# A change to a kernel

A Trainium2 kernel in raw Bass. Each change is traced through the code before it is run; then its result is given, and at the end why.

## The inputs

From the reference program:

~~~python
D_MODEL = 1024
BATCH = 1
SEQ = 256
DEPTH = 1
DEC_BATCH = 8
DEC_SEQ = 4
PAST_LEN = 2048
PAGE_SIZE = 128
N_META = 16
RW_WIDTH = D_MODEL // 2
RW_HEAD_DIM = 64
RW_HEADS = RW_WIDTH // RW_HEAD_DIM
RW_DECAY_LORA = 64
RW_AAA_LORA = 64
RW_GATE_LORA = 128
RW_GN_EPS = RW_HEAD_DIM * 1e-5
GDN_WIDTH = D_MODEL // 2
GDN_HEAD_DIM = 128
GDN_HEADS = GDN_WIDTH // GDN_HEAD_DIM
GDN_CONV = 4
GDN_CHUNK = 64
GDN_CONV_CH = 3 * GDN_WIDTH
N_GROUPS = 4
EXPERTS_PER_GROUP = 8
N_EXPERTS = N_GROUPS * EXPERTS_PER_GROUP
EXPERT_FF = 512
TOP_K_IN_GROUP = 2
RMS_EPS = 1e-6
RW_SIZES = (RW_WIDTH, RW_WIDTH, RW_WIDTH, RW_DECAY_LORA, RW_AAA_LORA, RW_GATE_LORA)
RW_COLS = sum(RW_SIZES)
GDN_COLS = 4 * GDN_WIDTH + 2 * GDN_HEADS
IN_COLS = RW_COLS + GDN_COLS + 2 * D_MODEL
kernel_name = 'hybrid_rwkv7_gdn_hmoe_step'
~~~

The reference program's inputs, by name, type and shape:

~~~text
x_prompt: float32 [1, 256, 1024]
x_sample: float32 [8, 4, 1024]
state_shift: float32 [1, 8, 1024]
state_wkv: float32 [1, 8, 8, 64, 64]
state_conv: float32 [1, 8, 3, 1536]
state_gdn: float32 [1, 8, 4, 128, 128]
meta_tokens: float32 [16, 1024]
norm1_w: float32 [1, 1024]
w_in: float32 [1, 1024, 5896]
mu_shift: float32 [1, 1792]
rw_w0: float32 [1, 512]
rw_w2: float32 [1, 64, 512]
rw_a0: float32 [1, 512]
rw_a2: float32 [1, 64, 512]
rw_g2: float32 [1, 128, 512]
rw_k_k: float32 [1, 512]
rw_k_a: float32 [1, 512]
rw_r_k: float32 [1, 8, 64]
rw_lnx_w: float32 [1, 512]
rw_lnx_b: float32 [1, 512]
gdn_conv_w: float32 [1, 4, 1536]
gdn_A_log: float32 [1, 4]
gdn_dt_bias: float32 [1, 4]
gdn_norm_w: float32 [1, 128]
w_oA: float32 [1, 512, 1024]
w_oB: float32 [1, 512, 1024]
w_o: float32 [1, 1024, 1024]
norm2_w: float32 [1, 1024]
router_g: float32 [1, 1024, 4]
router_g_b: float32 [1, 4]
router_e: float32 [1, 1024, 32]
router_e_b: float32 [1, 32]
moe_w_gate: float32 [1, 32, 1024, 512]
moe_w_up: float32 [1, 32, 1024, 512]
moe_w_down: float32 [1, 32, 512, 1024]
norm_f_w: float32 [1024]
~~~

## The kernel

This version passes the check below. Parts that the changes do not touch are left out, as marked.

~~~python
from contextlib import ExitStack
import numpy as np
import concourse.bass as bass
from concourse import mybir
F32 = mybir.dt.float32
I32 = mybir.dt.int32
ACT = mybir.ActivationFunctionType
ALU = mybir.AluOpType
AX = mybir.AxisListType
P = 128
D = 1024
KD = D // P
NSEQ, TSEQ, META, SEQ = 8, 4, 16, 256
C = 64
COL_META, COL_S, COL_P = 16, 32, 64
N = COL_P + SEQ
NC = N // C
M = N - COL_S
RW_T, QKV_T, Z_T = 14, 12, 4
IN_T = RW_T + QKV_T + Z_T
HR, HG = 8, 4
# ... lines 22 to 28 stand in the diff
XC = 7 * NSEQ + 3 + META + SEQ
CONVN = XC - 3
class Cols:
    def __init__(self):
        self.at, self.width = {}, 0
    def add(self, name, n):
        self.at[name] = (self.width, self.width + n)
        self.width += n
CST = Cols()
# ... lines 38 to 43 left out
PAR = Cols()
# ... lines 45 to 49 left out
def constants():
# ... lines 51 to 55 left out
    same = (i[:, None] // C == i[None] // C).astype(np.float32)
# ... lines 57 to 64 left out
    spread = np.broadcast_to((h[:, None, None] == h[None, :, None]), (8, 8, P))
# ... lines 66 to 72 left out
    incl = [g & (j[:, None] <= j[None]) for g in together]
# ... lines 74 to 95 left out
def build(nc, dram):
    ctx = ExitStack()
    with ctx:
# ... lines 99 to 102 left out
        cst = sb("cst", CST.width)
        par = sb("par", PAR.width)
        def K(name):
            return cst[:, CST.at[name][0]:CST.at[name][1]]
        def W(name):
            return par[:, PAR.at[name][0]:PAR.at[name][1]]
        def spread(ap, n):
            return ap.unsqueeze(len(ap.shape)).to_broadcast([*ap.shape, n])
        def over(ap, n):
            return ap.unsqueeze(1).to_broadcast([ap.shape[0], n, *ap.shape[1:]])
        xT = sb("xT", KD, N)
        yA = sb("yA", T4, M)
        yB = sb("yB", T4, M)
        rs = sb("rs", N)
# ... lines 117 to 152 left out
        BK = r.take(T4, NC, 2, C)
        GM = r.take(NC, HR, P)
        SV = r.take(NC, HR * C)
        BKt = r.take(NC, T4, P)
# ... lines 157 to 164 left out
        C0r = r.take(T4, 2, C)
        SVm = [r.take(HR * C) for _ in range(2)]
        STr = r.take(T4, P)
# ... lines 168 to 173 left out
        SW = at(proj_at, NSEQ, T4, P)
# ... lines 175 to 179 left out
        Dincl = r.take(HG, N)
        Dstr = r.take(HG, N)
        GA = r.take(NC, HG, C)
        QKD = r.take(NC, HG, C)
        sqg = at(r.pos, 8, N)
        kdec = r.take(NC, HG, P)
        bV = r.take(NC, HG, P)
# ... lines 187 to 194 left out
        srow = r.take(N)
# ... lines 196 to 209 left out
        xt2 = r.take(KD, 3 * P)
# ... lines 211 to 216 left out
        gate = r.take(3, E2)
        member = r.take(3, E)
        slot = r.take(3, E2)
        flag_f = r.take(1)
        flag = r.take(1).bitcast(I32)
# ... lines 222 to 227 stand in the diff
        gsel = [r.take(M) for _ in range(2)]
        silu = [r.take(M) for _ in range(2)]
# ... lines 230 to 232 left out
        xtok = r.take(3, D)
# ... lines 234 to 245 left out
        bank = [ctx.enter_context(nc.psum_tensor(f"bank{i}", [P, 512], F32)) for i in range(8)]
        def bk(i, *shape):
            v = bank[i][:, 0:int(np.prod(shape))]
            if len(shape) > 1:
                names = "abcde"[:len(shape)]
                v = v.rearrange(f"p ({' '.join(names)}) -> p {' '.join(names)}", **dict(zip(names, shape)))
            return v
        S = {n: sem(n) for n in (
# ... lines 254 to 261 left out
            "svm", "sm_mm", "sm_sb", "gn_in", "gn_d", "yA",
            "xc_init", "xc_step", "xc_ready", "xc_used", "conv_step", "conv_done", "silu_done", "z_done",
            "ab_rows", "ab_lin", "g_rows", "g_cum", "g_exp", "g_kd", "g_bc", "g_bc_dve", "g_bc_act", "d_arg", "d_exp", "d_done", "cols_tr", "ecol", "ecol2",
# ... lines 265 to 271 stand in the diff
            "act_own", "dve_own", "moe_own", "ab_sb", "acc_init", "stores",
            "at_zero", "inv_out", "inv_at0", "inv_at1", "inv_t10", "inv_t11", "inv_t1s0", "inv_t1s1", "inv_t20", "inv_t21", "inv_upd0", "inv_upd1")}
        for dense_step, same_as in (("gsel", "sp_sel"), ("gb_mm", "sp_comb"), ("gu_mm", "sp_gate"), ("silu", "sp_silu"),
# ... lines 275 to 280 stand in the diff
        jobs_r = [(GM[0:C, c, :, 0:C], XTr[0:C, c], T4, LEVELS if c else 4, invA[q], invX[q], invT[q], invXT[q])
                  for q, c in ((0, 1), (1, 2), (0, 3), (1, 4), (0, 0))]
# ... lines 283 to 287 left out
        before = {}
# ... lines 289 to 308 left out
            def step(ins):
                count[0] += 1
                ins.then_inc(S[name], 1)
                eng.wait_ge(S[name], count[0])
            return step
        halves = [(0, slice(0, C)), (1, slice(C, P))]
        n_stores = 7
# ... lines 316 to 325 stand in the diff
                    sp.dma_start(w_ring[k], dram["w_in"][bass.ds(2 * i + k, 1)].rearrange("a p k c -> p (a k) c"))\
# ... lines 327 to 333 stand in the diff
            for par_, rows_ in halves:
                sp.dma_start(dram["wkv_s"][rows_], SW[rows_, :, :, par_ * C:par_ * C + C]).then_inc(S["stores"], 16)
            sp.wait_ge(S["ch_st_sb"], NC)
            for par_, rows_ in halves:
                sp.dma_start(dram["wkv_p"][rows_], STr[rows_, :, par_ * C:par_ * C + C]).then_inc(S["stores"], 16)
            sp.wait_ge(S["conv_done"], QKV_T)
            sp.wait_ge(S["xc_ready"], QKV_T)
            sp.dma_start(dram["conv_out"], conv_out).then_inc(S["stores"], 16)
            sp.wait_ge(S["stores"], 16 * 6)
            sp.wait_ge(S["yA"], 1)
            sp.sem_inc(S["rwkv_over"], 1)
            sp.dma_start(SW, dram["gdn_in"]).then_inc(S["ld_sw"], 16)
            sp.wait_ge(S["sm_sb"], 2 * NSEQ)
            sp.dma_start(dram["gdn_s"], SW).then_inc(S["stores"], 16)
            sp.wait_ge(S["ch_st_sb"], 2 * NC)
            sp.dma_start(dram["gdn_p"], Sg).then_inc(S["stores"], 16)
# ... lines 350 to 357 left out
            def load_pair(i, part):
                for k in range(2):
                    if part < 2:
                        src = dram["w_gu"][bass.ds(2 * i + k, 1), :, part].rearrange("a p k c -> p (a k) c")
                        dst = wgu[k][:, part]
                    else:
                        src = dram["w_dn"][bass.ds(2 * i + k, 1)].rearrange("a p k c -> p (a k) c")
                        dst = wdn[k]
                    sp.dma_start(dst, src).then_inc(S[parts[part][0]], 16)
            for k in range(2):
                load_out(k, k)
            for k in range(2):
                sp.dma_start(wf_ring[k], dram["w_o"][k]).then_inc(S[f"ld_wf{k}"], 16)
# ... lines 371 to 385 left out
            def load_by_experts():
                for ld, _ in parts:
                    sp.wait_ge(S[ld], 32)
                for k in range(2):
                    sp.sem_inc(S[f"ld_e{k}"], 16)
                    sp.sem_inc(S[f"ld_d{k}"], 16)
# ... lines 392 to 406 left out
            sp.dma_start(dram["y"], acc).then_inc(S["stores"], 16)
            sp.wait_ge(S["stores"], 16 * 9)
# ... lines 409 to 418 stand in the diff
                with pe.Fori(first, end) as i:
                    for s in range(2):
                        pe.wait_ge(S[f"ld_w{s}"], 16 * i + 16)
                        pe.wait_ge(S["psum_free"], 2 * i + s + 1)
                        for k in range(KD):
# ... lines 424 to 429 stand in the diff
                for k in range(KD):
                    last = mm(bank[b][rows_, 0:N], wab[:, k, lo:lo + 4], xnT[:, k, :], start=(k == 0), stop=(k == KD - 1))
                last.then_inc(S["ab_done"], 1)
            project_in(SEG[0], SEG[1])
            pe.wait_ge(S["ab_sb"], 2)
            pe.wait_ge(S["lora_in"], 2)
            for part in range(3):
                for t in range(T4):
                    if part:
                        pe.wait_ge(S["lora_out"], T4 * (part - 1) + t + 1)
                    lo = slice(t * P, t * P + P)
# ... lines 441 to 449 left out
            pe.wait_ge(S["head_sq"], 1)
            for t in range(T4):
                last = mm(bank[3][0:8, 0:N], sum_r[:, t, :], t2[:, t, :], start=(t == 0), stop=(t == T4 - 1))
            last.then_inc(S["head_sum"], 1)
            project_in(SEG[1], SEG[2])
            pe.wait_ge(S["head_inv"], 1)
            pe.wait_ge(S["lora_out"], 3 * T4)
            for t in range(T4):
                mm(bk(4 + t, N), spread_r[0:8, t, :], small_r[0:8, :], start=True, stop=True).then_inc(S["head_spread"], 1)
# ... lines 459 to 463 left out
            pe.wait_ge(S["z_dead"], 1)
            for c in range(NC):
                for p_, rows_ in halves:
                    n = 2 * c + p_
                    if n >= 4:
                        pe.wait_ge(S["gm_done"], n - 3)
                    for t in range(T4):
# ... lines 471 to 500 stand in the diff
                if b == NSEQ - 1:
                    last.then_inc(S["s0_mm"], 1)
# ... lines 503 to 529 left out
            pe.wait_ge(S["bt_sb"], NC)
            invert("r")
            pe.wait_ge(S["s0_sb"], 1)
            def sample_state(name, n):
# ... lines 534 to 537 left out
                for t in range(T4):
                    lo = slice(t * P, t * P + P)
# ... lines 540 to 581 left out
            for t in range(T4):
                mm(bk(4 + t, M), K("center"), ty[:, t, COL_S:], start=True, stop=True).then_inc(S["gn_d"], 1)
            pe.wait_ge(S["head_sq"], 2)
            for t in range(T4):
                last = mm(bank[3][0:8, 0:M], sum_r[:, t, :], gn_sqv[:, t, :], start=(t == 0), stop=(t == T4 - 1))
            last.then_inc(S["head_sum"], 1)
            pe.wait_ge(S["head_inv"], 2)
            for t in range(T4):
                mm(bk(4 + t, M), spread_r[0:8, t, :], small_r[0:8, 0:M], start=True, stop=True).then_inc(S["head_spread"], 1)
# ... lines 591 to 596 stand in the diff
                    pe.wait_ge(S["g_bc_dve"], 2 * h)
                    pe.wait_ge(S["g_bc_act"], h)
                mm(bank[4][0:C, 0:N], spread_g[0:4, h, 0:C], rows[0:4, :], start=True, stop=True).then_inc(S["g_bc"], 1)
                mm(bank[5][0:C, 0:N], spread_g[32:36, h, 0:C], rows[32:36, :], start=True, stop=True).then_inc(S["g_bc"], 1)
                mm(bk(6, N), spread_g[0:4, h, :], row_tmp[0:4, :], start=True, stop=True).then_inc(S["g_bc"], 1)
# ... lines 602 to 626 stand in the diff
                if c >= 2:
                    pe.wait_ge(S["ga_done"], c - 1)
# ... lines 629 to 633 left out
            pe.wait_ge(S["kv_sb"], 2 * NC)
# ... lines 635 to 665 left out
            pe.wait_ge(S["head_sq"], 4)
            for h in range(HG):
                last = mm(bank[0][0:8, 0:M], sum_g[:, h, :], sqg_o[:, h, :], start=(h == 0), stop=(h == HG - 1))
            last.then_inc(S["head_sum"], 1)
            pe.wait_ge(S["head_inv"], 4)
            pe.wait_ge(S["sm_sb"], 2 * NSEQ)
            for h in range(HG):
                mm(bk(4 + h, M), spread_g[0:8, h, :], srow[0:8, 0:M], start=True, stop=True).then_inc(S["head_spread"], 1)
# ... lines 674 to 694 left out
            for k in range(KD):
                last = mm(bk(7, M), K("ones"), acc[:, k, :], start=(k == 0), stop=(k == KD - 1))
# ... lines 697 to 707 stand in the diff
                    last = mm(bank[6][:, m * E:m * E + E], K("before" if q == m else "ones"), member[:, q, :],
                              start=(q == 0), stop=(q == m))
            for m in range(3):
                last = mm(bank[6][:, 3 * E:4 * E], K("ones"), member[:, m, :], start=(m == 0), stop=(m == 2))
            last.then_inc(S["rt_pos"], 1)
            def dense():
                pe.wait_ge(S["gate"], 1)
# ... lines 715 to 718 left out
                with pe.Fori(0, E // 2) as i:
                    for s in range(2):
                        e = 2 * i + s
                        pe.wait_ge(S["gsel"], e + 1)
                        mm(bk(6, M), K("ones")[0:E, :], gsel[s][0:E, :], start=True, stop=True).then_inc(S["gb_mm"], 1)
# ... lines 724 to 733 left out
                        for j in range(KD):
                            pe.wait_ge(S["acc"], KD * e + j + 1)
                            for k in range(4):
# ... lines 737 to 750 stand in the diff
                        for m in range(3):
                            last = mm(bank[2 + k // 4][:, k % 4 * P:k % 4 * P + P], xtok[:, m, k * P:k * P + P],
                                      sel[:, m].rearrange("p s c -> p (s c)"), start=(m == 0), stop=(m == 2))
                    last.then_inc(S["sp_gather"], 1)
                def project(b, n_k, rows, weights):
                    for k in range(n_k):
                        for s in range(2):
                            half = slice(s * CAP, s * CAP + CAP)
                            last = mm(bank[b][half, :], rows[:, k, half], weights(s, k), start=(k == 0), stop=(k == n_k - 1))
                    return last
                def hidden(i, first):
# ... lines 762 to 767 left out
                    if not first:
                        pe.wait_ge(S["selT"], i)
# ... lines 770 to 780 left out
                def combine(i):
                    pe.wait_ge(S["sp_ye"], i)
                    pe.wait_ge(S["selT"], i)
                    for j in range(KD):
                        pe.wait_ge(S["sp_acc"], KD * (i - 1) + j + 1)
                        mm(bk(6 + j % 2, M), ye[:, j * P:j * P + P], selT[:, 0:M], start=True, stop=True).then_inc(S["sp_comb"], 1)
# ... lines 787 to 820 left out
        def _(act):
            A = nc.scalar.activation
# ... lines 823 to 830 stand in the diff
            def evict(first, end):
                with act.Fori(first, end) as i:
                    for s in range(2):
                        act.wait_ge(S["proj_done"], 2 * i + s + 1)
                        A(proj[:, bass.ds(2 * i + s, 1), :], bk(s, 1, N), ACT.Copy).then_inc(S["psum_free"], 1)
            evict(0, SEG[0])
            act.wait_ge(S["ab_done"], 2)
            A(ab_raw[0:4, :], bank[2][0:4, 0:N], ACT.Copy).then_inc(S["ab_sb"], 1)
            A(ab_raw[32:36, :], bank[3][32:36, 0:N], ACT.Copy).then_inc(S["ab_sb"], 1)
# ... lines 840 to 843 left out
            for part, (dst, bias) in enumerate(((tL, "w0"), (ta, "a0"), (tg, None))):
                for t in range(T4):
                    act.wait_ge(S["lora_mm"], T4 * part + t + 1)
                    if bias:
                        ins = A(dst[:, t, :], bk(4 + t, N), ACT.Sigmoid, bias=W(bias)[:, t:t + 1])
# ... lines 849 to 855 stand in the diff
            act.wait_ge(S["exps"], 1)
# ... lines 857 to 869 stand in the diff
                A(dst[:, COL_S:COL_P].rearrange("p (b t) -> p b t", t=TSEQ),
                  cv[:, 0:7 * NSEQ].rearrange("p (b t) -> p b t", t=7)[:, :, 0:TSEQ], ACT.Silu)
                A(dst[:, COL_META:COL_S], cv[:, 56:56 + META], ACT.Silu)
# ... lines 873 to 908 left out
            act.wait_ge(S["sv_zero"], 3)
            act.sem_inc(S["s0_sb"], 1)
            for c in range(NC):
                act.wait_ge(S["ch_rhs"], c + 1)
                A(Rs[0:C, :], bank[0][0:C, :], ACT.Copy).then_inc(S["ch_rhs_sb"], 1)
                act.wait_ge(S["ch_sa"], c + 1)
                A(SV[0:C, c, :], bank[1][0:C, :], ACT.Copy).then_inc(S["ch_sa_sb"], 1)
                act.wait_ge(S["ch_y"], c + 1)
                A(ty[:, :, c * C:c * C + C], bk(3, T4, C), ACT.Copy).then_inc(S["ch_y_sb"], 1)
# ... lines 918 to 920 left out
            ins.then_inc(S["head_sq"], 1)
            act.wait_ge(S["head_sum"], 2)
            A(small_r[0:8, 0:M], bank[3][0:8, 0:M], ACT.Sqrt, bias=K("gn_eps")[0:8], scale=1.0 / C).then_inc(S["head_root"], 1)
            A(proj[:, RW_T + QKV_T:, :], proj[:, RW_T + QKV_T:, :], ACT.Silu).then_inc(S["z_done"], 1)
            act.wait_ge(S["rwkv_over"], 1)
            act.wait_ge(S["ab_rows"], 1)
            act.wait_ge(S["silu_done"], QKV_T + 2)
            A(sqg[:, 0:8, :], proj[:, RW_T:RW_T + 8, :], ACT.Square).then_inc(S["head_sq"], 1)
            A(rows[32:36, :], ab_raw[32:36, :], ACT.Sigmoid).then_inc(S["ab_lin"], 1)
            nc.scalar.preload_act_table_set("natural_log_exp_and_others")
            step(A(row_tmp[0:4, :], ab_raw[0:4, :], ACT.Abs, bias=W("dt_bias")[0:4]))
            step(A(row_tmp[0:4, :], row_tmp[0:4, :], ACT.Exp, scale=-1.0))
            step(A(row_tmp[0:4, :], row_tmp[0:4, :], ACT.Ln, bias=K("one")[0:4]))
# ... lines 934 to 939 stand in the diff
            act.wait_ge(S["cols_tr"], 1)
            tr = bank[7][0:C, 0:NC * 96].rearrange("p (c r) -> p c r", c=NC)
            step(A(cols[0:C, :, 0:96], tr, ACT.Copy))
            A(ecols[0:C, :, 0:4], tr[:, :, 0:4], ACT.Exp)
# ... lines 944 to 951 stand in the diff
            c0 = bk(6, HG, 2, C)
            step(A(C0g[:, :, 0, COL_S:], c0[:, :, 0, COL_S:], ACT.Copy))
            act.sem_inc(S["s0_k"], 1)
            act.wait_ge(S["sv_zero"], 5)
            act.sem_inc(S["s0_sb"], 1)
            for c in range(NC):
                act.wait_ge(S["ch_sa"], NC + c + 1)
                A(VNs[c > 0][0:C, :], bank[1][0:C, :], ACT.Copy).then_inc(S["ch_sa_sb"], 1)
                act.wait_ge(S["ch_y"], NC + c + 1)
                A(oT[:, :, c * C:c * C + C], bk(3, HG, C), ACT.Copy).then_inc(S["ch_y_sb"], 1)
            act.wait_ge(S["ch_y_sb"], 2 * NC)
            A(sqg_o, oT[:, :, COL_S:], ACT.Square).then_inc(S["head_sq"], 1)
            act.wait_ge(S["head_sum"], 4)
            A(srow[0:8, 0:M], bank[0][0:8, 0:M], ACT.Sqrt, bias=K("eps")[0:8], scale=1.0 / P).then_inc(S["head_root"], 1)
# ... lines 966 to 973 left out
            act.wait_ge(S["h_done"], KD)
# ... lines 975 to 986 stand in the diff
                    for s in range(2):
                        for f in range(4):
                            act.wait_ge(S["gu_mm"], 8 * i + 4 * s + f + 1)
# ... lines 990 to 998 stand in the diff
                        ins = A(xe[:, 4 * half:4 * half + 4, :].rearrange("p k c -> p (k c)"), bank[2 + half][:, :], ACT.Copy)
                    ins.then_inc(S["xe"], 1)
                def pair(i):
# ... lines 1002 to 1005 left out
                    A(hidT.rearrange("p k c -> p (k c)"), bank[0][:, :], ACT.Copy).then_inc(S["hidT"], 1)
                    act.wait_ge(S["sp_selT"], i + 1)
                    A(selT[:, :], bk(1, 3 * P), ACT.Copy).then_inc(S["selT"], 1)
# ... lines 1009 to 1023 left out
            A(xt2[:, :, 0:M], acc, ACT.Square).then_inc(S["rms_sq"], 1)
            act.wait_ge(S["rms_mm"], 3)
            A(rs[:, 0:M], bk(7, M), ACT.Sqrt, bias=K("eps"), scale=1.0 / D).then_inc(S["rms_root"], 1)
# ... lines 1027 to 1037 stand in the diff
                    seqs = xc[s][:, 0:7 * NSEQ].rearrange("p (b t) -> p b t", t=7)
                    src = proj[:, bass.ds(n + RW_T, 1), :]
                    src_s = src[:, :, COL_S:COL_P].rearrange("p a (b t) -> p (a b) t", t=TSEQ)
                    cps = [
# ... lines 1042 to 1046 left out
                        (out[:, bass.ds(n, 1), 24:27], src[:, :, N - 3:]),
                    ]
                    for d_, s_ in cps:
                        ins = nc.gpsimd.tensor_copy(d_, s_)
# ... lines 1051 to 1061 stand in the diff
            dve.sem_inc(S["xc_used"], 2)
# ... lines 1063 to 1069 stand in the diff
            for k in range(KD):
                last = STT(xnT[:, k, :], xT[:, k, :], W("norm1")[:, k:k + 1], rs[:, :], ALU.mult, ALU.mult)
# ... lines 1072 to 1076 left out
            dve.sem_inc(S["x_packed"], 1)
            step(V.memset(row_tmp[:, 0:1], 0.0))
            with dve.Fori(0, RW_T) as i:
                dve.wait_ge(S["psum_free"], i + 3)
# ... lines 1081 to 1083 left out
                TT(row_tmp[:, COL_S:COL_P:TSEQ], z[:, 0:NSEQ], z[:, COL_S:COL_P:TSEQ], ALU.subtract).then_inc(S["shift_step"], 1)
                TT(row_tmp[:, COL_P:COL_P + 1], z[:, COL_S - 1:COL_S], z[:, COL_P:COL_P + 1], ALU.subtract)\
                    .then_inc(S["shift_step"], 1)
                dve.wait_ge(S["shift_step"], 4 * i + 3)
# ... lines 1088 to 1093 stand in the diff
            dve.wait_ge(S["lora_out"], T4)
            step(TS(t1[:, :, :], tL[:, :, :], -float(np.exp(-0.5)), None, ALU.mult))
# ... lines 1096 to 1100 left out
            dve.wait_ge(S["head_root"], 1)
            V.reciprocal(small_r[0:8, :], small_r[0:8, :]).then_inc(S["head_inv"], 1)
            for t in range(T4):
                dve.wait_ge(S["head_spread"], t + 1)
# ... lines 1105 to 1122 left out
            TT(t2[:, :, :], t2[:, :, :], spread(W("r_k"), N), ALU.mult).then_inc(S["bonus_in"], 1)
# ... lines 1124 to 1127 left out
            dve.sem_inc(S["z_dead"], 1)
# ... lines 1129 to 1134 left out
            for x in range(2):
                TT(BK[:, :, 1:, x, :], BK[:, :, 1:, x, :], spread(PTs[:, :, 1:NC], C), ALU.mult)
                v = BK[:, :, 0, x, COL_S:].rearrange("p t (b s) -> p t b s", s=TSEQ)
                TT(v, v, spread(PTs[:, :, NC:], TSEQ), ALU.mult)
                v = BK[:, :, 0, x, COL_META:COL_S]
# ... lines 1140 to 1153 stand in the diff
                if j == 0:
                    dve.wait_ge(S["xc_ready"], n + 1)
                    dve.wait_ge(S["silu_done"], n + 1)
                    TS(acc_, x, w_, None, ALU.mult).then_inc(S["conv_step"], 1)
                elif j < 3:
                    dve.wait_ge(S["conv_step"], 3 * n + j)
                    STT(acc_, x, w_, acc_, ALU.mult, ALU.add).then_inc(S["conv_step"], 1)
                else:
                    dve.wait_ge(S["conv_step"], 3 * n + 3)
                    STT(acc_, x, w_, acc_, ALU.mult, ALU.add).then_inc(S["conv_done"], 1)
                    dve.wait_ge(S["conv_done"], n + 1)
                    dve.sem_inc(S["xc_used"], 1)
            low = K("low").rearrange("p (l c) -> p l c", l=LEVELS).bitcast(I32)
            up = K("up").rearrange("p (l c) -> p l c", l=LEVELS).bitcast(I32)
            def invert(name):
                n_conv, n_out = 0, 0 if name == "r" else len(jobs_r)
                for two in rounds(name):
# ... lines 1171 to 1173 left out
                    for slot, n_jobs, n_levels, (_, _, n, _, A_T, X, _, X_T) in two:
# ... lines 1175 to 1177 left out
                        V.copy_predicated(halved(X_T, n), over(up[:, 0, :], 2 * n), halved(A_T, n)).then_inc(S[f"inv_upd{slot}"], 1)
# ... lines 1179 to 1197 left out
            dve.wait_ge(S["psum_free"], IN_T + 2)
# ... lines 1199 to 1244 left out
            for t in range(T4):
                dve.wait_ge(S["gn_d"], t + 1)
                CP(ty[:, t, COL_S:], bk(4 + t, M)).then_inc(S["gn_in"], 1)
            dve.wait_ge(S["gn_in"], T4)
            dve.wait_ge(S["head_root"], 2)
            V.reciprocal(small_r[0:8, 0:M], small_r[0:8, 0:M]).then_inc(S["head_inv"], 1)
            for t in range(T4):
                dve.wait_ge(S["head_spread"], T4 + t + 1)
# ... lines 1253 to 1257 left out
            TT(yA[:, :, :], y, tg[:, :, :], ALU.mult).then_inc(S["yA"], 1)
            dve.wait_ge(S["rwkv_over"], 1)
            step(V.memset(rows, 0.0))
            dve.sem_inc(S["ab_rows"], 1)
# ... lines 1262 to 1265 left out
            V.tensor_tensor_scan(rows[0:4, :], K("carry")[0:4], srow[0:4, :], 0.0, ALU.mult, ALU.add).then_inc(S["g_cum"], 1)
# ... lines 1267 to 1272 left out
            step(TT(rows[64:68, COL_S:COL_P].rearrange("p (b s) -> p b s", s=TSEQ),
                    g[:, COL_S + TSEQ - 1:COL_P:TSEQ].unsqueeze(2).to_broadcast([4, NSEQ, TSEQ]),
                    g[:, COL_S:COL_P].rearrange("p (b s) -> p b s", s=TSEQ), ALU.subtract))
# ... lines 1276 to 1281 stand in the diff
                TT(Dstr[0:C, h, :], K("strict")[0:C], bank[5][0:C, 0:N], ALU.mult).then_inc(S["g_bc_dve"], 1)
            dve.wait_ge(S["ecol"], 1)
            dve.wait_ge(S["g_bc_dve"], 2 * HG)
            for h in range(HG):
                v = Dincl[0:C, h, :].rearrange("p (c s) -> p c s", s=C)
                last = TT(v, v, spread(cols[0:C, :, h], C), ALU.subtract)
# ... lines 1288 to 1303 stand in the diff
                    ins = TT(KQ[:, t - 4, :, 0, :], src, ps, ALU.mult)
                ins.then_inc(S["kq_done"], 1)
            dve.wait_ge(S["kq_done"], 8)
# ... lines 1307 to 1311 left out
            for c in range(NC):
                for w_ in range(2):
# ... lines 1314 to 1320 stand in the diff
                TT(GA[0:C, c], ps[:, :, 0, :], Dstr[0:C, :, c * C:c * C + C], ALU.mult)
                TT(QKD[0:C, c], ps[:, :, 1, :], Dincl[0:C, :, c * C:c * C + C], ALU.mult).then_inc(S["ga_done"], 1)
            V.memset(C0g[:, :, :, 0:COL_S], 0.0).then_inc(S["sv_zero"], 1)
# ... lines 1324 to 1326 left out
            TT(C0g[:, :, 1, COL_S:], bk(6, HG, 2, C)[:, :, 1, COL_S:], eGb[:, :, COL_S:COL_P], ALU.mult).then_inc(S["sv_zero"], 1)
# ... lines 1328 to 1332 left out
            def sample_g(n):
                b, lo = n - 1, COL_S + TSEQ * n - 1
                step(TT(SW[:, b], SW[:, b], eGb[:, :, lo:lo + 1].to_broadcast([P, HG, P]), ALU.mult))
                dve.wait_ge(S["sm_mm"], NSEQ + 1 + n + 1)
                TT(SW[:, b], SW[:, b], bk(4 + n % 2, HG, P), ALU.add).then_inc(S["sm_sb"], 1)
            for c in range(NC):
                dve.wait_ge(S["ch_rhs"], NC + c + 1)
                step(TT(Rg[0:C], bk(0, HG, P)[0:C], spread(cols[0:C, c, 96:100], P), ALU.mult))
                TT(Rg[0:C], Rg[0:C], bV[0:C, c], ALU.add).then_inc(S["ch_rhs_sb"], 1)
# ... lines 1342 to 1357 left out
                lo = c * C + C - 1
                step(TT(Sg, Sg, eGb[:, :, lo:lo + 1].to_broadcast([P, HG, P]), ALU.mult))
                TT(Sg, Sg, bk(2, HG, P), ALU.add).then_inc(S["ch_st_sb"], 1)
            dve.wait_ge(S["head_root"], 4)
            V.reciprocal(srow[0:8, 0:M], srow[0:8, 0:M]).then_inc(S["head_inv"], 1)
            dve.wait_ge(S["z_done"], 1)
            for h in range(HG):
                dve.wait_ge(S["head_spread"], 2 * T4 + 8 + h + 1)
# ... lines 1366 to 1415 left out
            dve.sem_inc(S["rt_sum"], 1)
# ... lines 1417 to 1524 left out
def kernel(**inputs):
# ... lines 1526 to 1533 left out
    par = np.zeros((P, PAR.width), np.float32)
    def put(name, a, row=0):
        a = a.reshape(a.shape[0], -1)
        lo = PAR.at[name][0]
# ... lines 1538 to 1570 left out
    dram = {}
    for name, shape in SHAPES.items():
        arrays[name] = np.ascontiguousarray(arrays[name])
        assert arrays[name].shape == shape, (name, arrays[name].shape, shape)
        dram[name] = nc.dram_tensor(name, shape, F32, kind="ExternalInput").ap()
    for name, shape in OUT_SHAPES.items():
        dram[name] = nc.dram_tensor(name, shape, F32, kind="ExternalOutput").ap()
# ... lines 1578 to 1587 left out
~~~

## The check

Each version is built for the chip and then run in the instruction-level simulator with its race detector on. The run must end, and the outputs must be finite and agree with the reference within bounds. A version can fail by a data race, a semaphore race, a deadlock, NaN or inf, wrong values, a read of memory that it has not written, or a refusal by the build. The simulator fills memory that was never written with NaN and refuses most reads of bytes that still belong to an earlier tile. The race detector takes semaphore waits and drains, with what follows from them, as order. Queue order serves between TensorE's matmuls and transposes, except in the row-tile case below; on another engine it does not order a compute instruction's write after an earlier compute instruction's read, whatever the distance. It also counts as data races, when nothing orders them, two engines on one PSUM bank and 32-partition quadrant, reads included; two matmuls from different row tiles of one tiling mode into one bank and quadrant; and two Pool instructions in which different Q7 cores both read or both write the same 16 partitions, the cores being counted from each operand's start partition. A wait on an engine's compute instruction covers its earlier compute instructions. Most reads of SBUF or PSUM bytes last written under another tensor's name are refused, padding included.

## Change 1, to the kernel above

~~~diff
--- before.py
+++ after.py
@@ -22,7 +22,7 @@
 T4 = 4
 G, EG, E, FF = 4, 8, 32, 512
 LEVELS = 6
-SEG = (RW_T // 2, 9, 11, 13)
+SEG = (RW_T // 2, 9, 10, 13)
 TAPS = 3
 CAP = 64
 E2 = E + 4
@@ -222,6 +222,7 @@
         pair_at = r.pos
         sel, selG = r.take(3, 2, CAP), r.take(3, 2, CAP)
         selT = r.take(3 * P)
+        logitsT = selT
         hidT = r.take(4, 2 * CAP)
         dense_at = r.pos
         gateT = r.take(3 * P)
@@ -265,7 +266,7 @@
             "kq_done", "gram_g", "ga_done", "kv_tr", "kv_sb",
             "rwkv_over", "yB",
             "ld_wg0", "ld_wg1", "ld_wf0", "ld_wf1", "op_mm", "op_sig", "op_free", "op_merge", "fin_mm", "h_done",
-            "xt2", "rt_mm", "rt_sum", "rt_exp", "gate",
+            "xt2", "rt_mm", "rt_lin", "rt_sb", "rt_sum", "rt_exp", "gate",
             "ld_e0", "ld_e1", "ld_d0", "ld_d1", "acc", "gu_free",
             "rt_member", "rt_pos", "flag", "xt_tr", "xtok", "sp_sel", "sp_selg", "sp_gather", "xe", "sp_gate", "sp_up", "sp_silu",
             "sp_hid", "sp_ht", "hidT", "sp_dn", "sp_ye", "ld_gate", "ld_up", "ld_dn", "sp_comb", "sp_acc", "sp_selT", "selT", "moe_done", "y_ready",
@@ -275,6 +276,7 @@
                                     ("hid_step", "hidT"), ("hid", "sp_hid"), ("dn_mm", "sp_dn"), ("gt_tr", "sp_selT"),
                                     ("gateT", "selT")):
             S[dense_step] = S[same_as]
+        ones_at_start, eps_at_start = yA[:, 0, 0:P], yA[:, 1, 0:1]
         t_sq = AR.rearrange("p t c x s -> p (t c x s)").rearrange("p (k n) -> p k n", k=KD)
         xw, sgx = tbonus[0:C, 0, :], tbonus[:, 1, :]
         sqg_o = sqg.rearrange("p t n -> p (t n)")[:, 0:HG * M].rearrange("p (t n) -> p t n", t=HG)
@@ -316,10 +318,10 @@
         @block.sync
         def _(sp):
             sp.dma_start(xT[:, :, :], dram["xT"]).then_inc(S["ld_x"], 16)
-            sp.dma_start(cst[:, :], dram["cst"]).then_inc(S["ld_cst"], 16)
+            sp.dma_start(par[:, :], dram["par"]).then_inc(S["ld_par"], 16)
             for k in range(2):
                 sp.dma_start(w_ring[k], dram["w_in"][k]).then_inc(S[f"ld_w{k}"], 16)
-            sp.dma_start(par[:, :], dram["par"]).then_inc(S["ld_par"], 16)
+            sp.dma_start(cst[:, :], dram["cst"]).then_inc(S["ld_cst"], 16)
             with sp.Fori(1, IN_T // 2) as i:
                 for k in range(2):
                     sp.wait_ge(S["proj_done"], 2 * i + k - 1)
@@ -327,7 +329,7 @@
                       .then_inc(S[f"ld_w{k}"], 16)
             sp.wait_ge(S["x_packed"], 1)
             sp.dma_start(dram["shift_out"], x_out).then_inc(S["stores"], 16)
-            sp.wait_ge(S["z_dead"], 2)
+            sp.wait_ge(S["z_dead"], 3)
             for par_, rows_ in halves:
                 sp.dma_start(SW[rows_, :, :, par_ * C:par_ * C + C], dram["wkv_in"][rows_]).then_inc(S["ld_sw"], 16)
             sp.wait_ge(S["sm_sb"], NSEQ)
@@ -409,10 +411,10 @@
         @block.tensor
         def _(pe):
             mm = pe.matmul
-            pe.wait_ge(S["ld_cst"], 16)
+            pe.wait_ge(S["xc_init"], 1)
             pe.wait_ge(S["rms_sq"], 1)
             for k in range(KD):
-                last = mm(bk(7, N), K("ones"), t_sq[:, k, :], start=(k == 0), stop=(k == KD - 1))
+                last = mm(bk(7, N), ones_at_start, t_sq[:, k, :], start=(k == 0), stop=(k == KD - 1))
             last.then_inc(S["rms_mm"], 1)
             pe.wait_ge(S["xn"], 1)
             def project_in(first, end):
@@ -424,6 +426,7 @@
                             last = mm(bk(s, N), w_ring[s][:, k, :], xnT[:, k, :], start=(k == 0), stop=(k == KD - 1))
                         last.then_inc(S["proj_done"], 1)
             project_in(0, SEG[0])
+            pe.wait_ge(S["ld_cst"], 16)
             pe.wait_ge(S["ld_par"], 16)
             wab = W("ab").rearrange("p (k c) -> p k c", k=KD)
             for b, lo, rows_ in ((2, 0, slice(0, 4)), (3, 4, slice(32, 36))):
@@ -471,30 +474,30 @@
                         last = mm(bank[4 + n % 4][:, t * P:t * P + P], BK[rows_, t, c].rearrange("p a b -> p (a b)"),
                                   AR[rows_, t, c].rearrange("p a b -> p (a b)"), start=True, stop=True)
                     last.then_inc(S["gram_r"], 1)
-            project_in(SEG[3], IN_T // 2)
-            pe.wait_ge(S["psum_free"], IN_T + 2)
             flat = arena[:, proj_at:proj_at + IN_T * N]
             for c in range(NC):
                 if c >= 2:
                     pe.wait_ge(S["v_sb"], c - 1)
                 for t in range(T4):
                     lo = (8 + t) * N + C * c - C
-                    last = pe.transpose(bank[c % 2][:, t * P:t * P + P], flat[:, lo:lo + P], K("ident"))
+                    last = pe.transpose(bank[2 + c % 2][:, t * P:t * P + P], flat[:, lo:lo + P], K("ident"))
                 last.then_inc(S["v_tr"], 1)
+            project_in(SEG[3], IN_T // 2)
+            pe.wait_ge(S["psum_free"], IN_T + 2)
             pe.wait_ge(S["bar_done"], 1)
             pe.wait_ge(S["v_sb"], NC)
             for c in range(NC):
-                if c >= 2:
-                    pe.wait_ge(S["bt_sb"], c - 1)
+                if c >= 4:
+                    pe.wait_ge(S["bt_sb"], c - 3)
                 for t in range(T4):
-                    last = pe.transpose(bank[c % 2][:, t * P:t * P + P], BK[:, t, c].rearrange("p a b -> p (a b)"), K("ident"))
+                    last = pe.transpose(bank[c % 4][:, t * P:t * P + P], BK[:, t, c].rearrange("p a b -> p (a b)"), K("ident"))
                 last.then_inc(S["bt_tr"], 1)
             def start_states(name, b):
                 r, lo = name == "r", COL_S + TSEQ * b
                 c0 = bk(6, T4, 2, C)
                 if b == 0:
                     pe.wait_ge(S["ld_sw"], 32 if r else 48)
-                    pe.wait_ge(S["z_dead"], 2)
+                    pe.wait_ge(S["z_dead"], 3)
                 for t in range(T4):
                     src = AR[:, t, 0, :, lo:lo + TSEQ] if r else KQ[:, t, 0, :, lo:lo + TSEQ]
                     last = mm(c0[:, t, :, lo:lo + TSEQ], SW[:, b, t, :], src, start=True, stop=True)
@@ -591,6 +594,10 @@
             sum_g = K("sum_g").rearrange("p (t h) -> p t h", t=8)
             spread_g = K("spread_g").rearrange("p (t c) -> p t c", t=8)
             pe.wait_ge(S["yA"], 1)
+            pe.wait_ge(S["head_sq"], 3)
+            for t in range(8):
+                last = mm(bank[0][0:8, 0:N], sum_g[:, t, :], sqg[:, t, :], start=(t == 0), stop=(t == 7))
+            last.then_inc(S["head_sum"], 1)
             pe.wait_ge(S["g_kd"], 1)
             for h in range(HG):
                 if h:
@@ -602,25 +609,21 @@
             for c in range(NC):
                 last = pe.transpose(bank[7][0:C, c * 96:c * 96 + 96], rows[0:96, c * C:c * C + C], K("ident")[0:96, 0:96])
             last.then_inc(S["cols_tr"], 1)
-            pe.wait_ge(S["head_sq"], 3)
-            for t in range(8):
-                last = mm(bank[0][0:8, 0:N], sum_g[:, t, :], sqg[:, t, :], start=(t == 0), stop=(t == 7))
-            last.then_inc(S["head_sum"], 1)
             pe.wait_ge(S["head_inv"], 3)
             for t in range(8):
-                if t >= 2:
-                    pe.wait_ge(S["kq_done"], t - 1)
-                mm(bk(1 + t % 2, N), spread_g[0:8, t, :], srow[0:8, :], start=True, stop=True).then_inc(S["head_spread"], 1)
+                if t >= 3:
+                    pe.wait_ge(S["kq_done"], t - 2)
+                mm(bk(1 + t % 3, N), spread_g[0:8, t, :], srow[0:8, :], start=True, stop=True).then_inc(S["head_spread"], 1)
             pe.wait_ge(S["kq_done"], 8)
             pe.wait_ge(S["ecol2"], 1)
             for c in range(NC):
                 for w_ in range(2):
                     n = 2 * c + w_
-                    if n >= 2:
-                        pe.wait_ge(S["kv_sb"], n - 1)
+                    if n >= 4:
+                        pe.wait_ge(S["kv_sb"], n - 3)
                     for h in range(HG):
                         src = KQ[:, h, c, 0, :] if w_ == 0 else proj[:, 22 + h, c * C:c * C + C]
-                        last = pe.transpose(bank[n % 2][0:C, h * P:h * P + P], src, K("ident"))
+                        last = pe.transpose(bank[(0, 1, 4, 5)[n % 4]][0:C, h * P:h * P + P], src, K("ident"))
                     last.then_inc(S["kv_tr"], 1)
             pe.wait_ge(S["d_done"], 1)
             for c in range(NC):
@@ -697,11 +700,22 @@
             last.then_inc(S["rms_mm"], 1)
             pe.wait_ge(S["xt2"], 1)
             router = W("router").rearrange("p (k c) -> p k c", k=KD)
+            for k in range(KD):
+                last = mm(bank[5][0:36, 0:3 * P], router[:, k, :], xt2[:, k, :], start=(k == 0), stop=(k == KD - 1))
+            last.then_inc(S["rt_lin"], 1)
             for m in range(3):
-                for k in range(KD):
-                    last = mm(bank[6][:, m * 36:m * 36 + 36], xt2[:, k, m * P:m * P + P], router[:, k, :],
-                              start=(k == 0), stop=(k == KD - 1))
-            last.then_inc(S["rt_mm"], 1)
+                for half in range(2):
+                    n = 2 * m + half
+                    if n >= 4:
+                        pe.wait_ge(S["xtok"], n - 3)
+                    for k in range(4):
+                        last = pe.transpose(bank[n % 4][:, k * P:k * P + P], xt2[:, 4 * half + k, m * P:m * P + P], K("ident"))
+                    last.then_inc(S["xt_tr"], 1)
+                    if n == 0:
+                        pe.wait_ge(S["rt_sb"], 1)
+                        for q in range(3):
+                            last = pe.transpose(bank[6][:, q * 36:q * 36 + 36], logitsT[0:36, q * P:q * P + P], K("ident")[0:36, 0:36])
+                        last.then_inc(S["rt_mm"], 1)
             pe.wait_ge(S["rt_member"], 1)
             for m in range(3):
                 for q in range(m + 1):
@@ -737,14 +751,6 @@
                                 last = mm(bk(4 + j % 2, M), wdn[s][:, k, j * P:j * P + P], hid[s][:, k, :], start=(k == 0), stop=(k == 3))
                             last.then_inc(S["dn_mm"], 1)
             def sparse():
-                for m in range(3):
-                    for half in range(2):
-                        n = 2 * m + half
-                        if n >= 4:
-                            pe.wait_ge(S["xtok"], n - 3)
-                        for k in range(4):
-                            last = pe.transpose(bank[n % 4][:, k * P:k * P + P], xt2[:, 4 * half + k, m * P:m * P + P], K("ident"))
-                        last.then_inc(S["xt_tr"], 1)
                 pe.wait_ge(S["xtok"], 6)
                 def gather():
                     for k in range(KD):
@@ -823,8 +829,9 @@
             step = own(act, "act_own")
             act.wait_ge(S["ld_x"], 16)
             A(t_sq, xT[:, :, :], ACT.Square).then_inc(S["rms_sq"], 1)
+            act.wait_ge(S["xc_init"], 1)
             act.wait_ge(S["rms_mm"], 1)
-            A(rs[:, :], bk(7, N), ACT.Sqrt, bias=K("eps"), scale=1.0 / D).then_inc(S["rms_root"], 1)
+            A(rs[:, :], bk(7, N), ACT.Sqrt, bias=eps_at_start, scale=1.0 / D).then_inc(S["rms_root"], 1)
             act.sem_inc(S["psum_free"], 2)
             act.sem_inc(S["op_free"], 2)
             act.sem_inc(S["silu_done"], 2)
@@ -849,7 +856,6 @@
                     else:
                         ins = A(dst[:, t, :], bk(4 + t, N)[:, COL_S:], ACT.Copy)
                     ins.then_inc(S["lora_out"], 1)
-            evict(SEG[1], SEG[2])
             act.wait_ge(S["cum"], 2)
             A(teL[:, :, :], tL[:, :, :], ACT.Exp).then_inc(S["exps"], 1)
             A(t1[:, :, :], t1[:, :, :], ACT.Exp).then_inc(S["exps"], 1)
@@ -857,13 +863,14 @@
             A(tL[:, :, :], tL[:, :, :], ACT.Exp, scale=-1.0).then_inc(S["exps"], 1)
             act.wait_ge(S["head_sum"], 1)
             A(small_r[0:8, :], bank[3][0:8, 0:N], ACT.Sqrt, bias=K("eps")[0:8]).then_inc(S["head_root"], 1)
-            evict(SEG[2], IN_T // 2)
+            evict(SEG[1], SEG[3])
             for c in range(NC):
                 act.wait_ge(S["v_tr"], c + 1)
-                A(SV[C:P, c, :], bank[c % 2][C:P, :], ACT.Copy).then_inc(S["v_sb"], 1)
+                A(SV[C:P, c, :], bank[2 + c % 2][C:P, :], ACT.Copy).then_inc(S["v_sb"], 1)
+            evict(SEG[3], IN_T // 2)
             for c in range(NC):
                 act.wait_ge(S["bt_tr"], c + 1)
-                A(BKt[:, c].rearrange("p a b -> p (a b)"), bank[c % 2][:, :], ACT.Copy).then_inc(S["bt_sb"], 1)
+                A(BKt[:, c].rearrange("p a b -> p (a b)"), bank[c % 4][:, :], ACT.Copy).then_inc(S["bt_sb"], 1)
             def silu_conv(n):
                 act.wait_ge(S["conv_done"], n + 1)
                 cv, dst = conv_acc[n % 2], proj[:, RW_T + n, :]
@@ -934,6 +941,8 @@
             A(rs[0:4, 0:1], W("A_log")[0:4], ACT.Exp).then_inc(S["g_rows"], 1)
             act.wait_ge(S["g_cum"], 1)
             A(row_tmp[0:4, :], rows[0:4, :], ACT.Exp).then_inc(S["g_exp"], 1)
+            act.wait_ge(S["head_sum"], 3)
+            A(srow[0:8, :], bank[0][0:8, 0:N], ACT.Sqrt, bias=K("eps")[0:8]).then_inc(S["head_root"], 1)
             for h in range(HG):
                 act.wait_ge(S["g_bc"], 3 * h + 3)
                 A(eGb[:, h, :], bk(6, N), ACT.Copy).then_inc(S["g_bc_act"], 1)
@@ -944,8 +953,6 @@
             A(ecols[0:C, :, 4:8], tr[:, :, 64:68], ACT.Exp).then_inc(S["ecol"], 1)
             act.wait_ge(S["d_arg"], 1)
             A(Dincl[0:C], Dincl[0:C], ACT.Exp).then_inc(S["d_exp"], 1)
-            act.wait_ge(S["head_sum"], 3)
-            A(srow[0:8, :], bank[0][0:8, 0:N], ACT.Sqrt, bias=K("eps")[0:8]).then_inc(S["head_root"], 1)
             act.wait_ge(S["ga_done"], NC)
             invert("g")
             act.wait_ge(S["s0_mm"], 2)
@@ -975,12 +982,18 @@
             A(acc, hT, ACT.Square).then_inc(S["rms_sq"], 1)
             act.wait_ge(S["rms_mm"], 2)
             A(rs[:, 0:M], bk(7, M), ACT.Sqrt, bias=K("eps"), scale=1.0 / D).then_inc(S["rms_root"], 1)
+            act.wait_ge(S["rt_lin"], 1)
+            A(logitsT[0:36, :], bank[5][0:36, 0:3 * P], ACT.Copy).then_inc(S["rt_sb"], 1)
+            for n in range(6):
+                act.wait_ge(S["xt_tr"], n + 1)
+                A(xtok[:, n // 2, n % 2 * 512:n % 2 * 512 + 512], bank[n % 4][:, :], ACT.Copy).then_inc(S["xtok"], 1)
             nc.scalar.preload_act_table(ACT.Exp)
             act.wait_ge(S["rt_sum"], 1)
             step(A(rt4, rt4, ACT.Exp))
             A(rt1[3], rt1[3], ACT.Exp).then_inc(S["rt_exp"], 1)
             def dense():
                 act.wait_ge(S["gt_tr"], 1)
+                act.wait_ge(S["xtok"], 6)
                 A(gateT[0:E, :], bank[7][0:E, 0:3 * P], ACT.Copy).then_inc(S["gateT"], 1)
                 nc.scalar.preload_act_table(ACT.Silu)
                 with act.Fori(0, E // 2) as i:
@@ -990,9 +1003,6 @@
                             act.wait_ge(S["gu_free"], 8 * i + 4 * s + f + 1)
                             A(silu[f % 2], bk(2 * (f % 2), M), ACT.Silu).then_inc(S["silu"], 1)
             def sparse():
-                for n in range(6):
-                    act.wait_ge(S["xt_tr"], n + 1)
-                    A(xtok[:, n // 2, n % 2 * 512:n % 2 * 512 + 512], bank[n % 4][:, :], ACT.Copy).then_inc(S["xtok"], 1)
                 def take(i):
                     act.wait_ge(S["sp_gather"], i + 1)
                     for half in range(2):
@@ -1027,11 +1037,11 @@
         @block.gpsimd
         def _(pool):
             pool.wait_ge(S["ld_par"], 16)
-            pool.wait_ge(S["xc_init"], 2)
+            pool.wait_ge(S["xc_init"], 3)
             pool.wait_ge(S["psum_free"], 2 + IN_T)
             state = W("conv_state").rearrange("p (q b j) -> p q b j", q=QKV_T, b=NSEQ)
             out = conv_out
-            with pool.Fori(0, QKV_T // 2) as i:
+            def pad(i):
                 for s in range(2):
                     n = 2 * i + s
                     pool.wait_ge(S["xc_used"], n + 1)
@@ -1051,11 +1061,24 @@
                         ins.then_inc(S["xc_step"], 1)
                     pool.wait_ge(S["xc_step"], 12 * i + 6 * s + 6)
                     pool.sem_inc(S["xc_ready"], 1)
+            pad(0)
+            pool.wait_ge(S["v_sb"], NC)
+            pool.wait_ge(S["bar_done"], 1)
+            nc.gpsimd.memset(SV[0:C], 0.0).then_inc(S["sv_zero"], 1)
+            nc.gpsimd.memset(C0r[:, :, :, 0:COL_S], 0.0).then_inc(S["sv_zero"], 1)
+            nc.gpsimd.memset(STr, 0.0).then_inc(S["sv_zero"], 1)
+            pool.wait_ge(S["z_dead"], 1)
+            for p_, rows_ in halves:
+                nc.gpsimd.memset(SW[rows_, :, :, (1 - p_) * C:(2 - p_) * C], 0.0).then_inc(S["z_dead"], 1)
+            with pool.Fori(1, QKV_T // 2) as i:
+                pad(i)
         @block.vector
         def _(dve):
             V = nc.vector
             step = own(dve, "dve_own")
             TT, TS, STT, CP = V.tensor_tensor, V.tensor_scalar, V.scalar_tensor_tensor, V.tensor_copy
+            V.memset(eps_at_start, 1e-6)
+            V.memset(ones_at_start, 1.0).then_inc(S["xc_init"], 1)
             step(V.memset(xc[0][:, 56:59], 0.0))
             step(V.memset(xc[1][:, 56:59], 0.0))
             dve.sem_inc(S["xc_init"], 2)
@@ -1063,7 +1086,6 @@
             dve.sem_inc(S["gu_free"], 2)
             dve.sem_inc(S["acc"], 2)
             dve.wait_ge(S["ld_par"], 16)
-            dve.wait_ge(S["ld_cst"], 16)
             dve.wait_ge(S["rms_root"], 1)
             dve.wait_ge(S["ld_x"], 16)
             step(V.reciprocal(rs[:, :], rs[:, :]))
@@ -1088,6 +1110,7 @@
                 STT(z, row_tmp[:, :], W("mu")[:, bass.ds(i, 1)], z, ALU.mult, ALU.add).then_inc(S["shift_step"], 1)
                 dve.wait_ge(S["shift_step"], 4 * i + 4)
             dve.sem_inc(S["zc_done"], 1)
+            dve.wait_ge(S["ld_cst"], 16)
             zr, zk, zv = proj[:, 0:4, :], proj[:, 4:8, :], proj[:, 8:12, :]
             step(TT(tkk[:, :, :], zk, spread(W("k_k"), N), ALU.mult))
             TT(t2[:, :, :], tkk[:, :, :], tkk[:, :, :], ALU.mult).then_inc(S["head_sq"], 1)
@@ -1140,14 +1163,6 @@
                 last = TT(v, v, PTs[:, :, 0:1].to_broadcast([P, T4, META]), ALU.mult)
             step(last)
             dve.sem_inc(S["bar_done"], 1)
-            V.memset(SV[0:C], 0.0).then_inc(S["sv_zero"], 1)
-            dve.wait_ge(S["v_sb"], NC)
-            for p_, rows_ in halves:
-                last = V.memset(SW[rows_, :, :, (1 - p_) * C:(2 - p_) * C], 0.0)
-            step(last)
-            dve.sem_inc(S["z_dead"], 1)
-            V.memset(C0r[:, :, :, 0:COL_S], 0.0).then_inc(S["sv_zero"], 1)
-            V.memset(STr, 0.0).then_inc(S["sv_zero"], 1)
             cw = W("conv").rearrange("p (q j) -> p q j", q=QKV_T)
             def convolve(n, j):
                 w_, x, acc_ = cw[:, n, j:j + 1], xc[n % 2][:, j:j + CONVN], conv_acc[n % 2]
@@ -1276,6 +1291,8 @@
             dve.wait_ge(S["ab_lin"], 1)
             dve.wait_ge(S["g_exp"], 1)
             dve.sem_inc(S["g_kd"], 1)
+            dve.wait_ge(S["head_root"], 3)
+            V.reciprocal(srow[0:8, :], srow[0:8, :]).then_inc(S["head_inv"], 1)
             for h in range(HG):
                 dve.wait_ge(S["g_bc"], 3 * h + 2)
                 CP(Dincl[0:C, h, :], bank[4][0:C, 0:N]).then_inc(S["g_bc_dve"], 1)
@@ -1288,16 +1305,11 @@
             step(last)
             TS(Dincl[0:C], Dincl[0:C], 0.0, None, ALU.min).then_inc(S["d_arg"], 1)
             STT(cols[0:C, :, 96:100], cols[0:C, :, 32:36], -1.0, ecols[0:C, :, 0:4], ALU.mult, ALU.mult).then_inc(S["ecol2"], 1)
-            dve.wait_ge(S["d_exp"], 1)
-            step(TT(Dstr[0:C], Dstr[0:C], Dincl[0:C], ALU.mult))
-            TT(Dincl[0:C], Dincl[0:C], over(K("incl")[0:C], HG), ALU.mult).then_inc(S["d_done"], 1)
-            dve.wait_ge(S["head_root"], 3)
-            V.reciprocal(srow[0:8, :], srow[0:8, :]).then_inc(S["head_inv"], 1)
             dve.wait_ge(S["silu_done"], QKV_T + 2)
             for t in range(8):
                 dve.wait_ge(S["head_spread"], 2 * T4 + t + 1)
                 src = proj[:, RW_T + t, :].rearrange("p (c s) -> p c s", s=C)
-                ps = bk(1 + t % 2, NC, C)
+                ps = bk(1 + t % 3, NC, C)
                 if t < 4:
                     ins = STT(KQ[:, t, :, 1, :], src, float(P ** -0.5), ps, ALU.mult, ALU.mult)
                 else:
@@ -1314,7 +1326,10 @@
                     n = 2 * c + w_
                     dve.wait_ge(S["kv_tr"], n + 1)
                     col = ecols[0:C, c, 4:8] if w_ == 0 else cols[0:C, c, 32:36]
-                    TT((kdec, bV)[w_][0:C, c], bk(n % 2, HG, P)[0:C], spread(col, P), ALU.mult).then_inc(S["kv_sb"], 1)
+                    TT((kdec, bV)[w_][0:C, c], bk((0, 1, 4, 5)[n % 4], HG, P)[0:C], spread(col, P), ALU.mult).then_inc(S["kv_sb"], 1)
+            dve.wait_ge(S["d_exp"], 1)
+            step(TT(Dstr[0:C], Dstr[0:C], Dincl[0:C], ALU.mult))
+            TT(Dincl[0:C], Dincl[0:C], over(K("incl")[0:C], HG), ALU.mult).then_inc(S["d_done"], 1)
             for c in range(NC):
                 dve.wait_ge(S["gram_g"], c + 1)
                 ps = bk(2 + c % 2, HG, 2, C)[0:C]
~~~

### Trace

1. The diff, hunk by hunk.
- `SEG[2]` 11 → 10.
- `logitsT` aliases `selT`; new semaphores `rt_lin`, `rt_sb`.
- `ones_at_start`, `eps_at_start` are views of `yA`.
- SP loads `par` early, `cst` last; `wkv_in` loads wait `z_dead` 3.
- PE: first rms matmul waits `xc_init` 1; `ld_cst` wait follows `project_in(0, SEG[0])`.
- PE: v transposes go to banks 2/3, ahead of `project_in(SEG[3], ..)`; BK transposes use banks 0-3; `start_states` waits `z_dead` 3.
- PE: `head_sum` 3 matmuls move up; spread uses banks 1-3; kv transposes use 0,1,4,5.
- PE: router output transposed through bank 5, `logitsT`, bank 6; `xtok` transposes leave `sparse`.
- ACT: evict ranges regrouped; `srow` Sqrt moves up; `logitsT` and `xtok` copies before the Exp; `dense` waits `xtok` 6.
- Pool: `pad(0)` peeled; memsets of `SV`, `C0r`, `STr`, `SW` come from DVE.
- DVE: two new memsets; `ld_cst` wait later; `srow` reciprocal earlier; `d_done` block later.

2. Start. DVE raises `xc_init` to 1 with the `ones_at_start` memset, then adds 2 after two stepped memsets, so values run 1, 3. PE and ACT wait 1, Pool waits 3. The wait at 1 covers the earlier `eps_at_start` memset. Both views lie in `yA`, written under that name; `yA[:, 0, 0:P]` fits since M = 288. The final write of `yA` follows `head_spread` 5-8, behind both reads.

3. Who reads `cst` before a wait? PE waits `ld_cst` before the ab matmuls. ACT's first printed `K` use, `K("eps")[0:8]`, follows `head_sum` 1, raised by PE after that wait. DVE waits after the shift loop, whose printed lines use `W("mu")` only. Lines 840-843 and 1072-1083 are left out.

4. Projection loop. `psum_free` starts at 2; tile n waits n+1, the eviction of tile n-2. ACT evicts tiles 0-13, then `evict(7, 13)` after `head_root` 1, then v copies, then tiles 26-29. PE's `project_in(7, 9)`: tiles 14, 15 need 15, 16, given by `evict(0, 7)`. Tile 16 needs 17, the eviction of tile 14, now behind ACT's waits on `cum` 2 and `head_sum` 1. PE raises `head_sum` 1 before `project_in(7, 9)`. Does DVE raise `cum` without `head_root`, and ACT reach the eviction? DVE's lines 1096-1100 precede its `head_root` wait and are left out; the t1 computation just before them points to `cum` there, and ACT's unchanged order (`cum` 2, then `head_root`) forces it, since DVE blocks on `head_root` 1. No cycle arises. Lines 459-463, which presumably call the `SEG[2]` range, are left out.

5. v transposes into banks 2/3. Earlier readers: ab copies (`ab_sb` 2, waited) and the `small_r` Sqrt on bank 3 (`head_inv` 1, waited). Source `flat` for t=0, c=0 starts at 8·320−64 = 2496, inside tile 7; t=3, c=4 ends at 11·320+192+128 = 12·320. Only tiles 7-11 are read, settled before `z_dead` 1. c=2 waits `v_sb` 1, bank 2 freed; c=4 waits 3. ACT reaches the copies after evicting tile 25, which PE issued earlier. Tile 26 needs 27, already given; tile 28 needs 29, evicted after the five v copies, all issued before. No cycle.

6. BK transposes: waits `psum_free` 32 and `v_sb` 5 free banks 0-3; c=4 reuses bank 0 after `bt_sb` 1. `invert("r")` follows `bt_sb` 5.

7. `z_dead`: the printed increments are DVE's one at line 1128 and Pool's two, total 3. Pool waits for 1 before its increments, so PE's and Pool's waits at 1 are met only by DVE. Level 2 has no printed waiter.

8. Pool memsets. `SW = at(proj_at, ..)` covers 8·4·128 = 4096 elements, proj tiles 0-12 of 320. Readers: the v transposes (`v_sb` 5, waited) and DVE and lora reads before `bar_done`. `pad` reads tiles 14 onward. The SP loads fill the complementary columns after `z_dead` 3. `SV[0:C]` against ACT's `SV[C:P]`: disjoint, and ordered by `v_sb`. `t_sq` lives in `AR`, not these. `sv_zero` reaches 3 from Pool; ACT waits 3 before `s0_sb`. DVE's increments 4, 5 come after the r chain, which follows `s0_sb` 1. DVE's update of `STr` follows PE's chain matmuls, behind `s0_sb`.

9. Q7 rule: do different cores write the same 16 partitions? `SV`, `C0r`, `STr` memsets start at partition 0. For p_=0 the `SW` memset covers partitions 0-63 with cores 0-3. For p_=1 it starts at 64, so counted from the start, cores 0-3 write partitions 64-127. The `C0r` and `STr` memsets and `pad(0)`'s last copies write partitions 64-127 with cores 4-7. The check counts two Pool instructions whose different cores both write the same 16 partitions, without a condition on bytes. What lies between `nc.gpsimd.memset(STr, 0.0)` and the p_=1 memset? The only wait there is `pool.wait_ge(S["z_dead"], 1)`, met by DVE alone (step 7); no wait on `sv_zero`. The Trainium skill, GPSIMD Engine Reference, states that consecutive Pool instructions are no barrier between cores. `pad(0)` is closed by `xc_step` 12, but the `C0r`/`STr` memsets stay unordered against the p_=1 memset. Next, `pad(1)` writes `xc[0]` on all 128 partitions after `xc_used` 3, which DVE raises without waiting on `z_dead` 3 in the printed lines. Both pairs meet the rule: a data race on Pool.

10. GDN start. `srow` is now overwritten by ACT's Sqrt; its earlier reader, the scan, is covered by `act.wait_ge(S["g_cum"], 1)` just above. ACT raises `head_sq` 3 without PE help; `g_exp` and `ab_lin` precede the new `head_sum` wait, so `g_kd` arrives. Bank 0 is free by `yA` 1. Spread t=3 reuses bank 1 after `kq_done` 1; t=7 bank 2 after 5.

11. kv transposes: n=4 reuses bank 0 after `kv_sb` 1, n=9 bank 1 after 6. Banks 4/5 were read by DVE before `kq_done` 8. `d_done` now follows `kv_sb` 10; PE waits on it after all ten transposes, and `d_exp` needs only `d_arg`. No cycle.

12. Router. Bank 5 output is 36×384 fp32, inside one bank. Transposes of `logitsT[0:36]` follow `rt_sb` 1; `rt_mm` follows the last. ACT copies `logitsT` before `xt_tr` 1, so n=0 cannot block; n=4 waits `xtok` 1. Later `selT` writes follow `sp_selT`, after those PE reads. Whether `xtok` or `selT` overlap live buffers depends on lines 196-245, left out.

13. Weighing. Counts, banks and cycles close. The open place is step 9: a Pool memset starting at partition 64 next to full-partition Pool writes, with no wait on a Pool completion between them, on every schedule. The forecast is a data race.

Verdict before the run: it fails with a data race (chance of passing: 27 in 100).

### Result

The version failed with a data race.

~~~text
RaceCondition: Serialization hazard (Pool instruction with Q7 core 4 writing SBUF partitions 64-79 then Pool instruction with Q7 core 0 writing SBUF partitions 64-79): the earlier instruction is Pool instruction #19 and engine Pool is only synchronized with Pool instructions through #16 when the current instruction issues; two Q7 cores both reading, or both writing, the same 16 SBUF partitions at the same time can corrupt data and hang the Pool engine (seen on trn2 hardware). Make the Pool engine wait for the earlier instruction's completion before it issues the current one.
Earlier instruction:
I-3171 :  PL Memset out=[dt.float32@sb_arena_set+22578:[[41100, 128], [1, 512]]] mode=Const constant=0  update:S[sv_zero]++1
Current instruction:
I-3174 :  PL Memset out=[dt.float32@sb_arena_set+2635008:[[41100, 64], [128, 32], [1, 64]]] mode=Const constant=0  update:S[z_dead]++1
~~~

## Trying a fix

Step 9 found it: #19 is the `STr` memset, `S[sv_zero]++1`, and #20, `S[z_dead]++1`, is its `SW` memset from partition 64. Pool needs a wait on `sv_zero` 3 before the `SW` memsets and one on `z_dead` 3 before the remaining pads.

~~~diff
--- before.py
+++ after.py
@@ -1068,7 +1068,9 @@
             nc.gpsimd.memset(C0r[:, :, :, 0:COL_S], 0.0).then_inc(S["sv_zero"], 1)
             nc.gpsimd.memset(STr, 0.0).then_inc(S["sv_zero"], 1)
+            pool.wait_ge(S["sv_zero"], 3)
             pool.wait_ge(S["z_dead"], 1)
             for p_, rows_ in halves:
                 nc.gpsimd.memset(SW[rows_, :, :, (1 - p_) * C:(2 - p_) * C], 0.0).then_inc(S["z_dead"], 1)
+            pool.wait_ge(S["z_dead"], 3)
             with pool.Fori(1, QKV_T // 2) as i:
                 pad(i)
~~~

The two waits put Pool completions on both sides of the memset from partition 64. Both counts come from work already issued, so no cycle arises. DVE's fourth `sv_zero` increment follows `s0_sb`, hence the three counted ones; `z_dead` ends at 3. The two `SW` memsets write different partitions and need no wait between them. The remaining risk is a second fault in left-out lines, such as a buffer under `xtok` or a bank reused early. Chance of passing: 77 in 100.

The patched version passed the check.

The run confirms the two waits together in the simulator; the patched version was not run on a chip, and neither wait was tested alone. The cause numbers the `SW` memset from partition 64 as #20, but the message gives it no number, and in code order #20 is the `p_ = 0` half. The patch cures the fault and gives up overlap of that half with `STr`'s memset. It shares `STr`'s cores, so `sv_zero` 3 could be awaited just before the `p_ = 1` half.

## Why change 1 failed

The deciding rule is in the check: cores are counted from the operand's start partition, and different cores may not write the same 16 partitions unordered, even at disjoint bytes. The Trainium skill, GPSIMD Engine Reference, states that consecutive Pool instructions are no barrier between cores. In the passing kernel these memsets ran on DVE, where the rule does not apply. The message reports possible corruption and hangs on trn2.

The trace in hindsight. Step 4 is false in part. `SEG[1]` is 9, so the printed `evict(SEG[1], SEG[3])` is `evict(9, 13)`, tiles 18-25, not `evict(7, 13)`, and PE issues `project_in(7, 9)` before it raises `head_sum` 1, not after. The eviction of tiles 14-17 is in no printed line; behind `head_sum` 1, where the step put it, it would deadlock with tile 16. Its conclusion that no cycle arises is borne out by the passing run, and the forecast did not rest on it. Steps 3 and 12 also call whole ranges left out of which some lines are printed, such as 1077-1080 and the `xtok` line.

Step 9 decided it and named the reported pair. Its second pair, the `p_=1` memset against `pad(1)`, is closed in the patched version by the `z_dead` 3 wait; no run shows it alone. Steps 3, 4 and 12 rested on left-out lines, step 4 on an inference about `cum`. The patched version adds only two Pool waits to the failing one, so its pass settles those doubts for the simulator on the paths that the run took, not for the chip.

To carry over. When memsets or copies move to the Pool queue, compare the start partitions of the Pool instructions that no wait orders, neighbouring or not. Where different cores both write, or both read, the same 16 partitions, as from starts 0 and 64 here, look for a wait that covers the earlier one's completion. That can be a wait on its own semaphore, on a later Pool compute instruction's, or on another engine's increment that itself follows the completion. An increment from another engine that does not follow it, as `z_dead` 1 here, does not order them.
